# A change to a kernel

A Trainium2 kernel in Tile. Each change is traced through the code before it is run; then its result is given, and at the end why.

## The inputs

From the reference program:

~~~python
D_MODEL = 1024
BATCH = 1
SEQ = 256
DEPTH = 2
PLE_DIM = 256
DIFF_HEADS = 8
DIFF_HEAD_DIM = 64
DIFF_V_DIM = 2 * DIFF_HEAD_DIM
MLA_HEADS = 8
MLA_Q_RANK = 384
MLA_KV_RANK = 256
MLA_NOPE_DIM = 64
MLA_ROPE_DIM = 32
MLA_V_DIM = 64
ROPE_THETA = 10000.0
REL_BUCKETS = 32
REL_MAX_DIST = 128
DENSE_FF = 2816
N_EXPERTS = 8
TOP_K = 2
EXPERT_FF = 3584
EXPERT_BLOCK = 128
Q_BLOCK = 128
EPS = 1e-5
DEEPNORM_ALPHA = (2.0 * DEPTH) ** 0.25
DEEPNORM_BETA = (8.0 * DEPTH) ** -0.25
N_DENSE = (DEPTH + 1) // 2
N_MOE = DEPTH // 2
DIFF_Q_COLS = DIFF_HEADS * 2 * DIFF_HEAD_DIM
DIFF_K_COLS = DIFF_HEADS * 2 * DIFF_HEAD_DIM
DIFF_V_COLS = DIFF_HEADS * DIFF_V_DIM
GATE_COLS = 2 * D_MODEL
IN_SIZES = (DIFF_Q_COLS, DIFF_K_COLS, DIFF_V_COLS, MLA_Q_RANK, MLA_KV_RANK, MLA_ROPE_DIM, GATE_COLS)
IN_SPLIT_IDX = [sum(IN_SIZES[:j + 1]) for j in range(len(IN_SIZES) - 1)]
IN_COLS = sum(IN_SIZES)
kernel_name = "hybrid_diffattn_mla_gated_moe_deepnorm"
~~~

The reference program's inputs, by name, type and shape:

~~~text
x: float32 [1, 256, 1024]
p: float32 [2, 1, 256, 256]
positions: int32 [1, 256]
rel_bias_table: float32 [32, 8]
w_in: float32 [2, 1024, 5792]
b_gate: float32 [2, 2048]
lambda_q1: float32 [2, 64]
lambda_k1: float32 [2, 64]
lambda_q2: float32 [2, 64]
lambda_k2: float32 [2, 64]
diff_subln_g: float32 [2, 128]
mla_q_norm_g: float32 [2, 384]
w_uq: float32 [2, 384, 768]
mla_kv_norm_g: float32 [2, 256]
w_ukv: float32 [2, 256, 1024]
w_branch_diff: float32 [2, 1024, 1024]
w_branch_mla: float32 [2, 512, 1024]
w_out: float32 [2, 1024, 1024]
ln_mix_g: float32 [2, 1024]
ln_mix_b: float32 [2, 1024]
dense_w1: float32 [1, 1024, 2816]
dense_w3: float32 [1, 1024, 2816]
dense_w2: float32 [1, 2816, 1024]
router_w: float32 [1, 1024, 8]
expert_w1: float32 [1, 8, 1024, 3584]
expert_w3: float32 [1, 8, 1024, 3584]
expert_w2: float32 [1, 8, 3584, 1024]
w_ple_gate: float32 [2, 1024, 1024]
w_ple_proj: float32 [2, 256, 1024]
ln_ffn_g: float32 [2, 1024]
ln_ffn_b: float32 [2, 1024]
~~~

## The kernel

This version passes the check below. Parts that the changes do not touch are left out, as marked.

~~~python
import contextlib
import math
import numpy as np
import concourse.bass as bass
import concourse.tile as tile
from concourse import mybir
from concourse.masks import make_identity
F32 = mybir.dt.float32
F32R = mybir.dt.float32r
BF16 = mybir.dt.bfloat16
I32 = mybir.dt.int32
U32 = mybir.dt.uint32
AF = mybir.ActivationFunctionType
OP = mybir.AluOpType
AX = mybir.AxisListType
PSUM = bass.MemoryType.PSUM
D = 1024
T = 256
DEPTH = 2
KC = D // 128
H = 8
FF = 2816
NE = 8
EF = 3584
EPS = 1e-5
ALPHA = (2.0 * DEPTH) ** 0.25
# ... lines 27 to 30 left out
C_DQ, C_DK, C_DV, C_CQ, C_G = 0, 1024, 2048, 3072, 3744
BLK = (slice(0, 128), slice(128, 384))
MM_BUFS = 4
RAW_BUFS = 4
XRAW_BUFS = 2
HI_BUFS, XHI_BUFS = 3, 2
LO_BUFS, XLO_BUFS = 2, 2
MH_BUFS = 5
LCAP, SCAP = 128, 64
# ... lines 40 to 43 left out
    for _ in range(n):
# ... lines 45 to 49 left out
def shape_consts():
# ... lines 51 to 57 left out
    lo = np.array([np.min(n[bucket == i]) for i in b], np.float64)
    hi = np.array([np.max(n[bucket == i]) for i in b], np.float64)
    lo[0], hi[31] = -big, big
    c = np.zeros((128, 18), np.float32)
    c[:, 0] = np.tile(lo, 4)
    c[:, 1] = np.tile(hi, 4)
    c[:, 2:18] = inv[None, :]
    return c
class Net:
    def __init__(self, tc, ins, consts, out, tap=None):
        self.tc, self.nc, self.i, self.c, self.out = tc, tc.nc, ins, consts, out
        self.rsum = {}
# ... lines 70 to 76 stand in the diff
            raw = self.xp.tile([128, 2048], F32, name="raw", tag="xraw", bufs=XRAW_BUFS)
        else:
            raw = self.wp.tile([128, 2048], F32, name="raw", tag="raw", bufs=RAW_BUFS)
        self.turn += 1
        self.nc.sync.dma_start(raw[:, :a * b].rearrange("p (a b) -> p a b", a=a), src)
        return raw
    def parts(self, raw, a, b):
        nc = self.nc
        hi = self.wp.tile([128, 2048], F32R, name="whi", tag="whi", bufs=HI_BUFS)
        lo = self.wp.tile([128, 2048], F32R, name="wlo", tag="wlo", bufs=LO_BUFS)
        step = max(1, self.width // b) * b
        for c0 in range(0, a * b, step):
            s = slice(c0, min(c0 + step, a * b))
            self.latest = nc.scalar.copy(hi[:, s], raw[:, s])
            with self.after(self.hold.pop() if self.hold else None):
                nc.vector.tensor_tensor(lo[:, s], raw[:, s], hi[:, s], op=OP.subtract)
        return [[t[:, k * b:(k + 1) * b] for k in range(a)] for t in (hi, lo)]
    def stream(self, src, a, b):
        return self.parts(self.fetch(src, a, b), a, b)
    @staticmethod
    def rows(w, k0, nk, c0, ncol):
        return w[k0 * 128:(k0 + nk) * 128, c0:c0 + ncol].rearrange("(k p) n -> p k n", p=128)
    def mm3(self, ps, sh, sl, mh, ml, first, last):
        mm = self.nc.tensor.matmul
        mm(ps, sh, ml, start=first, stop=False)
        mm(ps, sh, mh, start=False, stop=False)
        mm(ps, sl, mh, start=False, stop=last)
    def after(self, i):
        return self.tc.issue_after(i.ins) if i else contextlib.nullcontext()
    def split(self, hi, lo, src):
        self.nc.scalar.copy(hi, src)
        self.nc.vector.tensor_tensor(lo, src, hi, op=OP.subtract)
    def rsqrt(self, y, s, n, d):
        nc = self.nc
        a = self.sp.tile([128, 16], F32, name="na", tag="na", bufs=3)[:, :n]
        nc.vector.tensor_scalar(a, s, -0.5 / d, -0.5 * EPS, op0=OP.mult, op1=OP.add)
        nc.vector.tensor_scalar(y.bitcast(I32), a.bitcast(I32), -0.5, RSQRT_MAGIC, op0=OP.mult, op1=OP.add)
        t = self.sp.tile([128, 16], F32, name="nt", tag="nt", bufs=3)[:, :n]
        for _ in range(3):
            if n == 1:
                nc.vector.scalar_tensor_tensor(t, y, a, y, op0=OP.mult, op1=OP.mult)
            else:
                nc.vector.tensor_tensor(t, y, y, op=OP.mult)
                nc.vector.tensor_tensor(t, t, a, op=OP.mult)
            nc.vector.scalar_tensor_tensor(y, t, 1.5, y, op0=OP.add, op1=OP.mult)
# ... lines 122 to 125 left out
        self.ident = cp.tile([128, 128], F32, name="ident")
# ... lines 127 to 135 left out
        for r0, nr, nm in ((0, 6, "mla_q_norm_g"), (6, 4, "mla_kv_norm_g"), (10, 2, "diff_subln_g")):
# ... lines 137 to 145 left out
        for c0 in (0, 256):
# ... lines 147 to 152 left out
        for a, nm in enumerate(("lambda_q1", "lambda_q2", "lambda_k1", "lambda_k2")):
# ... lines 154 to 169 left out
    def rope_tables(self):
        nc, cp, i = self.nc, self.cp, self.i
        with self.tc.tile_pool(name="rope", reuse_waits="tile", bufs=1) as rp:
# ... lines 173 to 205 left out
            self.cs = cp.tile([128, 2, 2, 16], F32, name="cs")
# ... lines 207 to 214 left out
        self.bias = self.bp.tile([128, H, 384], F32, name="bias")
# ... lines 216 to 221 left out
        parts = self.bparts = []
# ... lines 223 to 230 left out
        ih_, fh_ = (bp.tile([128, 768], F32, name=nm, tag="ed", bufs=2) for nm in ("bpi", "bpf"))
# ... lines 232 to 248 left out
    def bias_unit(self, u):
        nc, bp, fl = self.nc, self.mp, self.bpos
        lo, hi = self.cst[:, 0:1], self.cst[:, 1:2]
        qb, ng, k0, g0 = (0, 32, 320, 8 * u) if u < 4 else (1, 64, 256, 8 * (u - 4))
# ... lines 253 to 257 left out
        nc.vector.tensor_scalar(mx, d, lo, hi, op0=OP.max, op1=OP.min)
        nc.vector.tensor_tensor(oh, d, mx, op=OP.is_equal)
        ps = self.ap.tile([128, 512], F32, name="bps", tag="at")
# ... lines 261 to 266 left out
        if u in (3, 11):
            for c0 in ((0,) if u == 3 else (256,)):
                nc.gpsimd.affine_select(out=self.bias[:, :, c0:c0 + 128], in_=self.bias[:, :, c0:c0 + 128],
                                        pattern=[[0, H], [-1, 128]], compare_op=OP.is_ge, fill=NEG, base=0,
                                        channel_multiplier=1)
    def transpose_x(self, tb, cs=(0, 1)):
        nc = self.nc
        for k0 in (4 * c for c in cs):
            ps = self.ap.tile([128, 4, 128], F32, name="xps", tag="at")
            for k in range(4):
                nc.tensor.transpose(ps[:, k, :], self.x[:, tb, (k0 + k) * 128:(k0 + k + 1) * 128], self.ident)
            self.split(self.xh[:, k0:k0 + 4, tb * 128:(tb + 1) * 128],
                       self.xl[:, k0:k0 + 4, tb * 128:(tb + 1) * 128], ps)
    def new_xt(self):
        self.x2 = self.tp.tile([128, KC, 2, T], F32R, name="x2", tag="x2")
# ... lines 282 to 333 stand in the diff
            kk = k0 + k
            self.mm3(ps, lhs[0][:, kk, s], lhs[1][:, kk, s], hv[k], lv[k], kk == 0, kk == ntot - 1)
    def ws(self, ps, hv, lv, a, nk, rhs):
        cs = slice(a * 128, (a + 1) * 128)
        for k in range(nk):
            self.mm3(ps, hv[k][:, cs], lv[k][:, cs], rhs[0][:, k, :], rhs[1][:, k, :], k == 0, k == nk - 1)
    def wide(self, ps, hv, lv, a, nk, x2):
        mm = self.nc.tensor.matmul
        cs = slice(a * 128, (a + 1) * 128)
        both = ps.rearrange("p a b -> p (a b)")
        for k in range(nk):
            end = k == nk - 1
            hi = (both, hv[k][:, cs], x2[:, k].rearrange("p a b -> p (a b)"))
            lo = (ps[:, 0], lv[k][:, cs], x2[:, k, 0])
            for m, one in enumerate((lo, hi) if end else (hi, lo)):
                mm(*one, start=k == 0 and m == 0, stop=end and m == 1)
    def mixer(self, l):
        nc, i = self.nc, self.i
        w_in = i["w_in"][l]
        mp, sp = self.mp, self.sp
        xt = (self.xh, self.xl)
        first = l == 0
# ... lines 356 to 358 left out
        for c0, n in ((C_CQ, 384), (C_CQ + 384, 288)):
            pss = [self.mmp.tile([128, 512], F32, name="cps", tag="mm")[:, :n] for _ in range(2)]
            for k0 in (0, 4):
                hv, lv = self.ready.pop() if self.ready else self.stream(self.rows(w_in, k0, 4, c0, n), 4, n)
# ... lines 363 to 367 left out
        for j, (c0, n) in enumerate(((0, 384), (384, 288))):
# ... lines 369 to 371 left out
        for tb in range(2):
# ... lines 373 to 377 left out
        for tb in range(2):
# ... lines 379 to 411 left out
        vm = mp.tile([128, 2, H, 64], F32, name="vm", tag="vm")
# ... lines 413 to 419 left out
        hv, lv = self.stream(self.rows(i["w_ukv"][l], 0, 2, 0, 1024), 2, 1024)
# ... lines 421 to 431 left out
        for tb in range(2):
# ... lines 433 to 460 left out
        st = self.mla_scores(0, qt, kt)
# ... lines 462 to 473 left out
        gt = mp.tile([128, 2, 2 * D], F32, name="gt", tag="gt")
# ... lines 475 to 479 left out
                self.bg = mp.tile([128, 512], F32, name="bg", bufs=2)
# ... lines 481 to 493 left out
        st = self.diff_scores(l, 0, dq, dk)
        for h in range(H):
            e, rc = st
            if h + 1 < H:
                st = self.diff_scores(l, h + 1, dq, dk)
            pt = self.probs_t(e[:, 0])
            gates((h + 4) % 8)
            self.diff_out(h, pt, rc, v, oa, oss)
            if h % 4 == 3:
# ... lines 503 to 505 left out
                self.rsqrt(rv, ov, 8, 128)
# ... lines 507 to 509 left out
                for a in (0, 2):
                    ps = self.ap.tile([128, 2, T], F32, name="otp", tag="at")
                    for hh in range(2):
                        for tb in range(2):
                            nc.tensor.transpose(ps[:, hh, tb * 128:(tb + 1) * 128], oa[:, tb, h0 + a + hh, :], self.ident)
                    hs = slice(h0 + a, h0 + a + 2)
                    nc.scalar.mul(oth[:, hs], ps, self.sg[:, l:l + 1])
                    nc.vector.scalar_tensor_tensor(otl[:, hs], ps, self.sg[:, l:l + 1], oth[:, hs], op0=OP.mult, op1=OP.subtract)
        self.tap(f"oa{l}", oa)
        for g in (2, 3, 0, 1):
# ... lines 520 to 525 stand in the diff
        def branch(c, g, nm, lhs, ks):
            pss = [self.mmp.tile([128, 512], F32, name=nm, tag="mm") for _ in range(2)]
            gs = slice(g * D + c * 512, g * D + (c + 1) * 512)
            for k0 in range(0, ks, 4):
                hv, lv = self.stream(self.rows(i[("w_branch_diff", "w_branch_mla")[g]][l], k0, 4, c * 512, 512), 4, 512)
                for tb in range(2):
                    self.xs(pss[tb], hv, lv, k0, 4, tb, ks, lhs)
            for tb in range(2):
                nc.vector.tensor_tensor(gt[:, tb, gs], gt[:, tb, gs], pss[tb], op=OP.mult)
        def merged(c):
            cs = slice(c * 512, (c + 1) * 512)
            for tb in range(2):
                m = gt[:, tb, cs]
                nc.vector.tensor_tensor(m, m, gt[:, tb, D + c * 512:D + (c + 1) * 512], op=OP.add)
                ps = self.mmp.tile([128, 4, 128], F32, name="mtp", tag="mm")
                for q in range(4):
                    nc.tensor.transpose(ps[:, q, :], m[:, q * 128:(q + 1) * 128], self.ident)
                ts = slice(tb * 128, (tb + 1) * 128)
                self.split(mh[:, 4 * c:4 * c + 4, ts], ml[:, 4 * c:4 * c + 4, ts], ps)
        def wout(k0, g):
            return self.stream(self.rows(i["w_out"][l], k0, 4, g * 512, 512), 4, 512)
        branch(0, 1, "bbp", (obh, obl), 4)
        branch(0, 0, "bap", (oth, otl), KC)
        branch(1, 1, "bbp", (obh, obl), 4)
        merged(0)
        branch(1, 0, "bap", (oth, otl), KC)
        for g in range(2):
            w = wout(0, g)
            for tb in range(2):
                self.xs(acc[tb][g], *w, 0, 4, tb, KC, (mh, ml))
# ... lines 556 to 565 stand in the diff
        t = sp.tile([128, 4, 16], F32, name="rk", bufs=2)
        tt(t[:, 0], kr[:, 0:16], cos, op=OP.mult)
        tt(t[:, 1], kr[:, 16:32], sin, op=OP.mult)
        tt(t[:, 2], kr[:, 0:16], sin, op=OP.mult)
        tt(t[:, 3], kr[:, 16:32], cos, op=OP.mult)
        kd = ka[:, :, 64:96]
        tt(kd[:, :, 0:16], t[:, 0:1].to_broadcast([128, H, 16]), t[:, 1:2].to_broadcast([128, H, 16]), op=OP.subtract)
# ... lines 573 to 575 left out
        u = sp.tile([128, 4, H, 16], F32, name="rq", bufs=1)
# ... lines 577 to 582 left out
    def mla_scores(self, h, qt, kt):
        nc, sp = self.nc, self.sp
# ... lines 585 to 609 left out
    def diff_scores(self, l, h, dq, dk):
        nc, mp, sp = self.nc, self.mp, self.sp
        e = mp.tile([128, 2, 384], F32, name="ed", tag="ed", bufs=2)
# ... lines 613 to 615 left out
        for m in range(2):
# ... lines 617 to 625 left out
            for b, r in enumerate(BLK):
                self.exp = nc.scalar.activation(e[:, m, r], e[:, m, r], AF.Exp, bias=mx[:, m, b:b + 1],
                                                accum_out=sm[:, m, b:b + 1])
# ... lines 629 to 634 left out
    def diff_out(self, h, st, rc, v, oa, oss):
        o = self.av(st, v[:, :, h, :], 128, [(oa[:, b, h, :], rc[:, 0, b:b + 1]) for b in range(2)])
        for b in range(2):
            self.nc.scalar.activation(o[:, 2 + b, :], oa[:, b, h, :], AF.Square, accum_out=oss[:, h, b:b + 1])
    def probs_t(self, e):
        nc = self.nc
        pt = self.ap.tile([128, 4, 128], F32, name="ptp", tag="at")
        for j in range(3):
            nc.tensor.transpose(pt[:, j, :], e[:, j * 128:(j + 1) * 128], self.ident)
        st = self.mp.tile([128, 3, 128], F32, name="pts", tag="pts", bufs=2)
        nc.scalar.copy(st, pt[:, 0:3, :])
        return st
    def av(self, st, v, n, dst):
        nc = self.nc
        o = self.ap.tile([128, 4, 128], F32, name="avp", tag="at")
        nc.tensor.matmul(o[:, 0, :n], st[:, 0, :], v[:, 0, :], start=True, stop=True)
        nc.tensor.matmul(o[:, 1, :n], st[:, 1, :], v[:, 0, :], start=True, stop=False)
        nc.tensor.matmul(o[:, 1, :n], st[:, 2, :], v[:, 1, :], start=False, stop=True)
# ... lines 653 to 676 stand in the diff
    def gate_add(self, pr, pss, g):
        nc = self.nc
        for tb in range(2):
            gs = slice(g * 512, (g + 1) * 512)
            sg = self.mp.tile([128, 512], F32, name="plsg", tag="mh", bufs=3)
            nc.scalar.activation(sg, pss[tb], AF.Sigmoid)
            nc.vector.tensor_tensor(pr[:, tb, gs], pr[:, tb, gs], sg, op=OP.mult)
            nc.vector.scalar_tensor_tensor(self.x[:, tb, gs], self.x[:, tb, gs], ALPHA, pr[:, tb, gs],
                                           op0=OP.mult, op1=OP.add)
    def gate_ps(self):
        return [self.mmp.tile([128, 512], F32, name="plps", tag="mm") for _ in range(2)]
    def gate_mm(self, pss, w, n, tbs=(0, 1)):
        for tb in tbs:
            self.xs(pss[tb], *w, 4 * (n % 2), 4, tb, KC, (self.xh, self.xl))
    def ple_gate(self, l, pr):
        for g in range(2):
            pss = self.gate_ps()
# ... lines 694 to 696 left out
    def dense(self, j):
        nc, i, mp = self.nc, self.i, self.mp
        w1, w3, w2 = (i[k][j] for k in ("dense_w1", "dense_w3", "dense_w2"))
        blocks = [(c0, min(512, FF - c0)) for c0 in range(0, FF, 512)]
        acc = [[self.ap.tile([128, 512], F32, name="dacc", tag="at") for _ in range(2)] for _ in range(2)]
        def up(w, c0, n):
            pss = [self.mmp.tile([128, 512], F32, name="hps", tag="mm")[:, :n] for _ in range(2)]
            nk = 2048 // n
            for k0 in range(0, KC, nk):
                hv, lv = self.stream(self.rows(w, k0, nk, c0, n), nk, n)
# ... lines 707 to 719 left out
        def down(c0, n, hh, hl, between=None):
            r0 = c0 // 128
            w = [self.stream(self.rows(w2, r0 + q, 2, 0, D), 2, D) for q in range(0, n // 128, 2)]
            for tb in range(2):
                s = slice(tb * 128, (tb + 1) * 128)
                for q in range(n // 128):
                    for c in range(2):
                        cs = slice(c * 512, (c + 1) * 512)
                        hv, lv = w[q // 2]
# ... lines 729 to 735 left out
        prev, last = None, []
        for c0, n in blocks:
            pa = up(w1, c0, n)
            hs = []
            for tb in range(2):
                h = mp.tile([128, 512], F32, name="hf", bufs=4)
                nc.scalar.activation(h[:, :n], pa[tb], AF.Silu)
                hs.append(h)
            t = turned(prev[2], prev[1]) if prev else None
            pb = up(w3, c0, n)
            for tb in range(2):
                nc.vector.tensor_tensor(hs[tb][:, :n], hs[tb][:, :n], pb[tb], op=OP.mult)
            if prev:
# ... lines 749 to 757 stand in the diff
        self.first = []
    def route_tables(self):
        nc, rp = self.nc, self.rp
        self.io = rp.tile([128, 128], F32, name="io")
        nc.gpsimd.iota(self.io, pattern=[[1, 128]], base=0, channel_multiplier=0, allow_small_or_imprecise_dtypes=True)
        self.place = rp.tile([128, NP, 2], F32, name="place")
        nc.gpsimd.iota(self.place, pattern=[[1, NP], [NP, 2]], base=0, channel_multiplier=0,
                       allow_small_or_imprecise_dtypes=True)
        self.ut = self.mp.tile([128, 2, 128], BF16, name="ut")
        nc.gpsimd.memset(self.ut, 1.0)
        nc.gpsimd.affine_select(out=self.ut[:, 0, :], in_=self.ut[:, 0, :], pattern=[[1, 128]], compare_op=OP.is_gt,
                                fill=0.0, base=0, channel_multiplier=-1)
# ... lines 770 to 857 stand in the diff
        i8 = mp.tile([128, 2, 8], U32, name="i8")
        f8 = mp.tile([128, 2, 8], F32, name="f8")
        for tb in range(2):
            nc.vector.max(v8[:, tb], lg[:, tb])
        for tb in range(2):
            nc.vector.max_index(i8[:, tb], v8[:, tb], lg[:, tb])
        nc.vector.tensor_copy(f8, i8)
        eq = mp.tile([128, 2, 2, NE], F32, name="eq")
        m = mp.tile([128, 2, NE], F32, name="mem")
        self.mb = mp.tile([128, 2, NE], BF16, name="memb")
        nc.vector.tensor_tensor(eq, f8[:, :, 0:2, None].to_broadcast([128, 2, 2, NE]),
                                self.io[:, None, None, :NE].to_broadcast([128, 2, 2, NE]), op=OP.is_equal)
        nc.vector.tensor_tensor(self.mb, eq[:, :, 0], eq[:, :, 1], op=OP.add)
        nc.vector.tensor_tensor(m, eq[:, :, 0], eq[:, :, 1], op=OP.add)
        gg = mp.tile([128, 2, 2], F32, name="gg")
        nc.vector.tensor_tensor(gg[:, :, 1:2], v8[:, :, 1:2], v8[:, :, 0:1], op=OP.subtract)
        return m, gg, eq
    def counts(self):
        nc, ut, mb = self.nc, self.ut, self.mb
        ps = self.ap.tile([128, 512], F32, name="rkp", tag="at")
# ... lines 878 to 888 left out
    def rank(self, ps):
        nc, mp, rp = self.nc, self.mp, self.rp
        st = self.rst = mp.tile([128, 6, NE], F32, name="rst")
# ... lines 892 to 909 left out
        nc, mp, st = self.nc, self.mp, self.rst
# ... lines 911 to 916 left out
        for tb in range(2):
# ... lines 918 to 928 left out
        for tb in range(2):
# ... lines 930 to 945 left out
    def two(self, ps, st, mh, ml, first, last):
        mm = self.nc.tensor.matmul
        mm(ps, st, ml, start=first, stop=False)
        mm(ps, st, mh, start=False, stop=last)
    def plan(self, jobs):
        blocks = [(m, c0, min(1024, EF - c0)) for m in range(len(jobs)) for c0 in range(0, EF, 1024)]
        steps, prev = [], None
        for bi, (m, c0, n) in enumerate(blocks):
# ... lines 954 to 963 left out
        self.blocks, self.steps = self.plan(self.jobs)
        self.raws, self.expert = [], {}
        for _ in range(ahead):
            self.more()
    def more(self):
        t = len(self.raws)
        if t >= len(self.steps):
            return
        kind, bi, mat, k0, nk = self.steps[t]
        m, c0, n = self.blocks[bi]
        if m not in self.expert:
            q, role, _ = self.jobs[m]
            self.expert[m] = self.nc.values_load(self.meta[0:1, 2 * q + role:2 * q + role + 1],
                                                 engines=[mybir.EngineType.SP], min_val=0, max_val=NE - 1)
        if kind == "up":
            nm, r, c0 = ("expert_w1", "expert_w3")[mat], k0, c0
        else:
            nm, r, c0, n = "expert_w2", c0 // 128 + k0, 0, D
        w = self.i[nm][self.j][bass.ds(self.expert[m], 1), r * 128:(r + nk) * 128, c0:c0 + n]
        self.raws.append((self.fetch(w.rearrange("o (k p) n -> p (o k) n", p=128), nk, n), nk, n))
    def side(self, name, dt, turn, own, extra):
# ... lines 985 to 1001 stand in the diff
        mid, end = ({s: [] for s in range(len(steps) + 8)} for _ in range(2))
        first, last = {}, {}
        for s, (kind, bi, mat, k0, nk) in enumerate(steps):
            first.setdefault((kind, bi, mat), s)
            last[kind, bi, mat] = s
        self.his, self.los = [], []
        gs, ups, hid, accs, turn = {}, {}, {}, {}, {}
        def new_g(q):
            gs[q] = mp.tile([128, KC, 3, 128], F32R, name="g", bufs=2)
        order = list(dict.fromkeys(q for q, _, _ in self.jobs))
# ... lines 1012 to 1017 stand in the diff
            s0 = first["up", bi, 0]
            mid[s0 - 6].append(lambda q=q: self.select(q))
            mid[s0].append(lambda q=q: new_g(q))
            for x in range(4):
                end[s0 + x].append(lambda q=q, x=x: self.gather(gs[q], q, (2 * x, 2 * x + 1), wide))
        for bi, (m, c0, n) in enumerate(blocks):
            small, nb = self.jobs[m][2], n // 512
            s1, s3 = last["up", bi, 0], last["up", bi, 1]
            d0 = first["down", bi, 0]
            if small:
                for mat, s in ((0, s1), (1, s3)):
                    mid[s + 1].append(lambda bi=bi, mat=mat: self.lift(ups, hid, bi, mat))
            else:
                mid[s1 + 1].append(lambda bi=bi: self.gated(ups, hid, bi))
                mid[s3 + 1].append(lambda bi=bi: self.product(ups, hid, bi))
            if bi + 1 < len(blocks):
# ... lines 1034 to 1040 stand in the diff
                mid[t + (1 if short else 2)].append(lambda bi=bi: self.turn_mult(turn, bi))
                mid[t + (2 if short else 3)].append(lambda bi=bi: self.turn_small(turn, bi))
            else:
                mid[t + 1].append(lambda bi=bi: self.turn_large(turn, bi))
            if c0 + n == EF:
                d1 = last["down", bi, 0]
                over = m == len(self.jobs) - 1
                mid[max(d1 - 3, d0)].append(lambda m=m: self.sel_t(accs, m))
                x, y, z = (d1, d1, d1) if over else (d1 + 1, d1 + 1, d1 + 2)
                (end if over else mid)[x].append(lambda m=m: self.acc_split(accs, m))
                for part in range(1 if over else 4):
                    end[y if over else y + part].append(
                        lambda m=m, part=part, over=over: self.combine(accs, m, range(4) if over else (part,), done if over else None))
        ah, al = HI_BUFS + XHI_BUFS - 1, LO_BUFS + XLO_BUFS - 1
# ... lines 1055 to 1058 left out
        for s, (kind, bi, mat, k0, nk) in enumerate(steps):
# ... lines 1060 to 1064 left out
            m, c0, n = blocks[bi]
            q, role, small = self.jobs[m]
            hi, lo = self.his[s], self.los[s]
            if kind == "up":
                if k0 == 0:
                    ups[bi, mat] = [self.mmp.tile([128, 512], F32, name="mps", tag="mm") for _ in range(n // 512)]
                g = gs[q]
                for k in range(nk):
                    kk = k0 + k
                    for c in range(n // 512):
                        w = [t[:, k * n + c * 512:k * n + (c + 1) * 512] for t in (hi, lo)]
                        ends = kk == 0, kk == KC - 1
                        if small:
                            self.two(ups[bi, mat][c], g[:, kk, 1], *w, *ends)
                        else:
                            self.mm3(ups[bi, mat][c], g[:, kk, 0], g[:, kk, 2], *w, *ends)
            else:
# ... lines 1082 to 1096 stand in the diff
        return self.mp.tile([128, 512], F32, name="mh", bufs=self.mh)
    def lift(self, ups, hid, bi, mat):
        out = []
        for ps in ups.pop((bi, mat)):
            h = self.hidden()
            self.nc.scalar.copy(h, ps)
            out.append(h)
        hid.setdefault(bi, []).append(out)
    def gated(self, ups, hid, bi):
        hid[bi] = []
        for ps in ups.pop((bi, 0)):
            h = self.hidden()
            self.nc.scalar.activation(h, ps, AF.Silu)
            hid[bi].append(h)
    def product(self, ups, hid, bi):
        for h, ps in zip(hid[bi], ups.pop((bi, 1))):
            self.nc.vector.tensor_tensor(h, h, ps, op=OP.mult)
    def turn_pe(self, hid, turn, bi):
        nc = self.nc
        small = self.jobs[self.blocks[bi][0]][2]
        hs = hid.pop(bi)
        turn[bi] = {"ps": []}
# ... lines 1119 to 1131 left out
        for ps in turn[bi]["ps"]:
# ... lines 1133 to 1136 left out
        for s, ps in zip(turn[bi]["s"], turn[bi]["ps"]):
            self.nc.vector.tensor_tensor(s, s, ps[:, 1], op=OP.mult)
    def turn_small(self, turn, bi):
        hh = self.mp.tile([128, 2, 4, 128], F32R, name="hi", tag="hi", bufs=2)
        for n, s in enumerate(turn[bi]["s"]):
            self.split(hh[:, n, :, :SCAP], hh[:, n, :, SCAP:], s)
        turn[bi] = {"st": (hh,)}
    def turn_large(self, turn, bi):
        hh, hl = (self.mp.tile([128, 2, 4, 128], F32R, name=nm, tag=nm, bufs=2) for nm in ("hi", "lo"))
        for n, ps in enumerate(turn[bi]["ps"]):
            self.split(hh[:, n], hl[:, n], ps)
        turn[bi] = {"st": (hh, hl)}
    def sel_t(self, accs, m):
        q, _, small = self.jobs[m]
        st = accs[m]["st"] = self.mp.tile([128, T], F32R, name="selt", bufs=2)
        ps = self.ap.tile([128, 512], F32, name="stp", tag="at")
        c0 = LCAP * small
        for tb in range(2):
            self.nc.tensor.transpose(ps[:, tb * 128:(tb + 1) * 128], self.sel[:, tb, q, c0:c0 + 128].bitcast(F32), self.ident)
        self.nc.scalar.copy(st, ps[:, :T])
    def acc_split(self, accs, m):
        yh, yl = (self.mp.tile([128, D], F32R, name=nm, tag=nm, bufs=2) for nm in ("hi", "lo"))
        for c in range(2):
            self.split(yh[:, c * 512:(c + 1) * 512], yl[:, c * 512:(c + 1) * 512], accs[m]["acc"][c])
        accs[m]["y"] = yh, yl
    def combine(self, accs, m, parts, done):
        nc = self.nc
        q, role, _ = self.jobs[m]
        st, (yh, yl) = accs[m]["st"], accs[m]["y"]
        for part in parts:
            tb, c = part // 2, part % 2
            cs = slice(c * 512, (c + 1) * 512)
            ps = self.ap.tile([128, 512], F32, name="cbp", tag="at")
            nc.tensor.matmul(ps, st[:, tb * 128:(tb + 1) * 128], yh[:, cs], start=True, stop=False)
            nc.tensor.matmul(ps, st[:, tb * 128:(tb + 1) * 128], yl[:, cs], start=False, stop=True)
            kw = {"accum_out": self.rsum[tb][:, c:c + 1]} if done else {}
            gate = self.info[:, 2 + tb, 2 * q + role:2 * q + role + 1]
# ... lines 1174 to 1181 stand in the diff
            self.run(self.finish)
        over = nc.values_load(self.meta[0:1, 2 * NE:], min_val=0, max_val=T)
        with tc.If(over > 0):
            for r in (0, 1, 2, NP, NP + 1, NP + 2):
                q, role = r % NP, r // NP
                cap = SCAP if role else LCAP
                n = nc.values_load(self.meta[0:1, NE + 2 * q + role:NE + 2 * q + role + 1], min_val=0, max_val=T)
                with tc.If(n > cap):
                    for tb in range(2):
                        nc.vector.tensor_scalar(self.sel[:, tb, q, :LCAP], self.io, float(cap),
                                                self.info[:, tb, 2 * q + role:2 * q + role + 1],
                                                op0=OP.add, op1=OP.is_equal)
                    self.begin(j, [(q, role, 0)])
                    self.run(None, False)
                    for tb in range(2):
# ... lines 1197 to 1204 stand in the diff
        return tc.tile_pool(name=name, bufs=1, reuse_waits="tile", **kw)
    with pool("const") as cp, pool("small") as sp, pool("weights") as wp, \
            tc.tile_pool(name="mm", bufs=MM_BUFS, space=PSUM) as mmp, tc.tile_pool(name="at", bufs=8 - MM_BUFS, space=PSUM) as ap:
        n.cp, n.sp, n.wp, n.mmp, n.ap = cp, sp, wp, mmp, ap
        with pool("bias") as n.bp, pool("xt") as n.tp:
            for l in range(DEPTH):
                with pool("mix") as n.mp:
                    if l == 0:
                        n.start()
# ... lines 1214 to 1222 stand in the diff
                        n.norm_and_transpose("ln_ffn", l)
                        n.tap(f"x{2 * l + 1}", n.x)
        l = 1
# ... lines 1226 to 1232 stand in the diff
                with pool("experts") as n.mp:
                    n.moe()
                n.xp = None
_INS = ["x", "p", "positions", "rel_bias_table", "w_in", "b_gate", "lambda_q1", "lambda_k1", "lambda_q2", "lambda_k2",
        "diff_subln_g", "mla_q_norm_g", "w_uq", "mla_kv_norm_g", "w_ukv", "w_branch_diff", "w_branch_mla", "w_out",
        "ln_mix_g", "ln_mix_b", "dense_w1", "dense_w3", "dense_w2", "router_w", "expert_w1", "expert_w3", "expert_w2",
        "w_ple_gate", "w_ple_proj", "ln_ffn_g", "ln_ffn_b"]
# ... lines 1240 to 1256 left out
~~~

## The check

Each version is built for the chip and then run in the instruction-level simulator with its race detector on. The run must end, and the outputs must be finite and agree with the reference within bounds. A version can fail by a data race, a semaphore race, a deadlock, NaN or inf, wrong values, a read of memory that it has not written, or a refusal by the build. The simulator fills memory that was never written with NaN and refuses most reads of bytes that still belong to an earlier tile. Tile gives a tile its slot at its first write; tiles of one tag take their slots in the order in which the code first writes them, while other ready work may be reordered; a deadlock over slots is found when the kernel is built.

## Change 1, to the kernel above

~~~diff
--- before.py
+++ after.py
@@ -70,7 +70,7 @@
         self.hold, self.first = [], []
         self.ready = []
         self.xp, self.turn, self.width = None, 0, 1024
-        self.mh, self.manual, self.lv = 3, False, {}
+        self.mh = 3
         self.tap = tap or (lambda name, ap: None)
     def fetch(self, src, a, b):
         if self.xp is not None and self.turn % (RAW_BUFS + XRAW_BUFS) < XRAW_BUFS:
@@ -282,52 +282,60 @@
         self.xh, self.xl = self.x2[:, :, 0], self.x2[:, :, 1]
     def load_gb(self, nm, l, pool, **kw):
         t = pool.tile([128, 2, D], F32, name="gb", **kw)
+        return self.fill_gb(nm, l, t)
+    def fill_gb(self, nm, l, t):
         for n, k in enumerate("gb"):
             s = self.i[f"{nm}_{k}"]
             self.nc.gpsimd.dma_start(t[:, n], bass.AP(tensor=s.tensor, offset=s.offset + l * D, ap=[[0, 128], [1, D]]))
         return t[:, 0], t[:, 1]
-    def finish(self, tb):
-        if tb == 0:
-            self.last = self.load_gb("ln_ffn", 1, self.mp, tag="g", bufs=2)
-            self.fu = self.mp.tile([128, 2, D], F32, name="fu", tag="g", bufs=2)
-        def store(tb, c):
-            cs = slice(c * 512, (c + 1) * 512)
-            self.nc.sync.dma_start(self.out[0, tb * 128:(tb + 1) * 128, cs], self.fu[:, tb, cs])
-        self.layernorm(tb, *self.last, self.fu, store, self.fu)
+    def finish_load(self):
+        self.last = self.load_gb("ln_ffn", 1, self.mp, tag="g", bufs=2)
+    def finish(self):
+        g, b = self.last
+        self.fu = self.mp.tile([128, 2, D], F32, name="fu", tag="g", bufs=2)
+        for tb in range(2):
+            self.ln_start(tb, g, self.fu)
+        self.ln_root(0, 2)
+        for tb in range(2):
+            for c in range(2):
+                cs = slice(c * 512, (c + 1) * 512)
+                self.ln_scale(tb, b, self.fu, c, self.fu)
+                self.nc.sync.dma_start(self.out[0, tb * 128:(tb + 1) * 128, cs], self.fu[:, tb, cs])
     def residual(self, tb, c, ps, f):
         xv = self.x[:, tb, c * 512:(c + 1) * 512]
         if c == 0:
             self.rsum[tb] = self.sp.tile([128, 2], F32, name="rsum", bufs=2)
         self.nc.vector.scalar_tensor_tensor(xv, xv, f, ps, op0=OP.mult, op1=OP.add,
                                             accum_out=self.rsum[tb][:, c:c + 1])
-    def layernorm(self, tb, g, b, u, after, out=None):
+    def layernorm(self, tb, g, b, u, after):
         self.ln_start(tb, g, u)
-        self.ln_end(tb, b, u, after, out)
-    def ln_start(self, tb, g, u):
+        with self.after(self.first[1] if self.first else None):
+            self.ln_root(tb)
+        for c in range(2):
+            i = self.ln_scale(tb, b, u, c)
+            if tb == 0:
+                self.hold = [i] * 4
+            after(tb, c)
+    def ln_start(self, tb, g, u, tag="mh"):
         nc, sp = self.nc, self.sp
         r = self.x[:, tb]
         s = self.rsum[tb]
         nm = sp.tile([128, 1], F32, name="lnm", bufs=2)
-        v = sp.tile([128, 1], F32, name="lv", bufs=2)
-        w = self.mp.tile([128, D], BF16, name="lnw", tag="mh", bufs=self.mh)
+        if tb == 0:
+            self.lv = sp.tile([128, 2], F32, name="lv", bufs=2)
+            self.ly = sp.tile([128, 2], F32, name="ly", bufs=2)
+        w = self.mp.tile([128, D], BF16, name="lnw", tag=tag, bufs=self.mh if tag == "mh" else 2)
         nc.vector.tensor_scalar(nm, s[:, 0:1], s[:, 1:2], -1.0 / D, op0=OP.add, op1=OP.mult)
         with self.after(self.first[0] if tb and self.first else None):
-            nc.scalar.activation(w, r, AF.Square, bias=nm, accum_out=v)
+            nc.scalar.activation(w, r, AF.Square, bias=nm, accum_out=self.lv[:, tb:tb + 1])
         nc.vector.scalar_tensor_tensor(u[:, tb], r, nm, g, op0=OP.add, op1=OP.mult)
-        self.lv[tb] = v
-    def ln_end(self, tb, b, u, after, out=None):
-        nc = self.nc
-        y = self.sp.tile([128, 1], F32, name="ly", bufs=2)
-        u, r = u[:, tb], self.x[:, tb]
-        out = r if out is None else out[:, tb]
-        with self.after(self.first[1] if self.first else None):
-            self.rsqrt(y, self.lv[tb], 1, D)
-        for c in range(2):
-            cs = slice(c * 512, (c + 1) * 512)
-            i = nc.vector.scalar_tensor_tensor(out[:, cs], u[:, cs], y, b[:, cs], op0=OP.mult, op1=OP.add)
-            if tb == 0 and out is r and not self.manual:
-                self.hold = [i] * 4
-            after(tb, c)
+    def ln_root(self, tb, n=1):
+        self.rsqrt(self.ly[:, tb:tb + n], self.lv[:, tb:tb + n], n, D)
+    def ln_scale(self, tb, b, u, c, out=None):
+        cs = slice(c * 512, (c + 1) * 512)
+        out = self.x if out is None else out
+        return self.nc.vector.scalar_tensor_tensor(out[:, tb, cs], u[:, tb, cs], self.ly[:, tb:tb + 1], b[:, cs],
+                                                   op0=OP.mult, op1=OP.add)
     def xs(self, ps, hv, lv, k0, nk, tb, ntot, lhs):
         s = slice(tb * 128, (tb + 1) * 128)
         for k in range(nk):
@@ -520,6 +528,7 @@
             gs = slice(g * 512, (g + 1) * 512)
             with self.tc.issue_after(self.exp.ins):
                 nc.scalar.activation(gt[:, :, gs], gt[:, :, gs], AF.Sigmoid)
+        self.ple_load(l)
         mh = mp.tile([128, KC, T], F32R, name="mh", tag="dq")
         ml = mp.tile([128, KC, T], F32R, name="ml", tag="dk")
         acc = [[self.ap.tile([128, 512], F32, name="yo", tag="at") for _ in range(2)] for _ in range(2)]
@@ -556,10 +565,26 @@
             if g == 0:
                 merged(1)
         w = [wout(4, g) for g in range(2)]
-        for tb in range(2):
-            for g in range(2):
-                self.xs(acc[tb][g], *w[g], 4, 4, tb, KC, (mh, ml))
-                self.residual(tb, g, acc[tb][g], ALPHA)
+        gbu = mp.tile([128, 2, 2, D], F32, name="gbu", tag="gt")
+        g, b = self.fill_gb("ln_mix", l, gbu[:, 0])
+        u = gbu[:, 1]
+        with self.tc.manual_schedule():
+            for tb in range(2):
+                for c in range(2):
+                    self.xs(acc[tb][c], *w[c], 4, 4, tb, KC, (mh, ml))
+            self.ple_product()
+            for c in range(2):
+                self.residual(0, c, acc[0][c], ALPHA)
+            self.ln_start(0, g, u, "bg")
+            self.residual(1, 0, acc[1][0], ALPHA)
+            self.ln_root(0)
+            self.ln_scale(0, b, u, 0)
+            self.residual(1, 1, acc[1][1], ALPHA)
+            self.ln_start(1, g, u, "bg")
+            self.ln_scale(0, b, u, 1)
+            self.ln_root(1)
+            for c in range(2):
+                self.ln_scale(1, b, u, c)
     def rope(self, tb, kr, qa, ka):
         tt, sp = self.nc.vector.tensor_tensor, self.sp
         cos, sin = (self.cs[:, s, tb, :] for s in (0, 1))
@@ -653,24 +678,33 @@
         nc.scalar.mul(dst[0][0], o[:, 0, :n], dst[0][1])
         nc.vector.tensor_scalar(dst[1][0], o[:, 1, :n], dst[1][1], None, op0=OP.mult)
         return o
-    def ple_proj(self, l):
-        nc, i = self.nc, self.i
-        pt = self.mp.tile([128, 2, 256], F32, name="pt")
-        nc.gpsimd.dma_start(pt, i["p"][l, 0].rearrange("(t p) c -> p t c", p=128))
-        pth = self.mp.tile([128, 2, T], F32R, name="pth")
-        ptl = self.mp.tile([128, 2, T], F32R, name="ptl")
+    def ple_load(self, l):
+        nc, mp = self.nc, self.mp
+        pt = mp.tile([128, 2, 256], F32, name="pt", tag="vm")
+        nc.gpsimd.dma_start(pt, self.i["p"][l, 0].rearrange("(t p) c -> p t c", p=128))
+        w = self.fetch(self.rows(self.i["w_ple_proj"][l], 0, 2, 0, D), 2, D).rearrange("p (a b) -> p a b", a=2)
+        wph, wpl = (mp.tile([128, 2, D], F32R, name=nm, tag=tag) for nm, tag in (("wph", "t1"), ("wpl", "t2")))
+        for k in range(2):
+            self.split(wph[:, k], wpl[:, k], w[:, k])
+        pth, ptl = (mp.tile([128, 2, T], F32R, name=nm, tag="ed", bufs=2) for nm in ("pth", "ptl"))
         ps = self.ap.tile([128, 2, T], F32, name="ptps", tag="at")
         for k in range(2):
             for tb in range(2):
                 nc.tensor.transpose(ps[:, k, tb * 128:(tb + 1) * 128], pt[:, tb, k * 128:(k + 1) * 128], self.ident)
-        self.first = [nc.scalar.copy(pth, ps), nc.vector.tensor_tensor(ptl, ps, pth, op=OP.subtract)]
+        self.split(pth, ptl, ps)
+        self.ple = (wph, wpl), (pth, ptl)
+    def ple_product(self):
+        w, p = self.ple
+        self.prs = {}
+        for tb in range(2):
+            for g in range(2):
+                ps = self.prs[tb, g] = self.mmp.tile([128, 512], F32, name="prps", tag="mm")
+                gs = slice(g * 512, (g + 1) * 512)
+                self.xs(ps, [w[0][:, k, gs] for k in range(2)], [w[1][:, k, gs] for k in range(2)], 0, 2, tb, 2, p)
+    def ple_out(self):
         pr = self.mp.tile([128, 2, D], F32, name="pr")
-        hv, lv = self.stream(self.rows(i["w_ple_proj"][l], 0, 2, 0, D), 2, D)
-        for tb in range(2):
-            for g in range(2):
-                ps = self.mmp.tile([128, 512], F32, name="prps", tag="mm")
-                self.xs(ps, [w[:, g * 512:(g + 1) * 512] for w in hv], [w[:, g * 512:(g + 1) * 512] for w in lv], 0, 2, tb, 2, (pth, ptl))
-                nc.scalar.copy(pr[:, tb, g * 512:(g + 1) * 512], ps)
+        for (tb, g), ps in self.prs.items():
+            self.nc.scalar.copy(pr[:, tb, g * 512:(g + 1) * 512], ps)
         return pr
     def gate_tile(self, l, n):
         return self.rows(self.i["w_ple_gate"][l], 4 * (n % 2), 4, (n // 2) * 512, 512), 4, 512
@@ -749,9 +783,9 @@
                 down(prev[0], prev[1], *t, (lambda: last.extend(turned(hs, n))) if c0 + n == FF else None)
             prev = (c0, n, hs)
         down(prev[0], prev[1], *last)
-    def norm_and_transpose(self, nm, l, u=None, gb=None):
-        u = self.mp.tile([128, 2, D], F32, name="lnu") if u is None else u
-        g, b = gb or self.load_gb(nm, l, self.mp, tag="gb")
+    def norm_and_transpose(self, nm, l):
+        u = self.mp.tile([128, 2, D], F32, name="lnu")
+        g, b = self.load_gb(nm, l, self.mp, tag="gb")
         self.new_xt()
         for tb in range(2):
             self.layernorm(tb, g, b, u, lambda tb, c: self.transpose_x(tb, (c,)))
@@ -770,88 +804,56 @@
         self.fold = rp.tile([128, 64], F32, name="fold")
     def before_moe(self, l, xp):
         nc, mp, rp, j = self.nc, self.mp, self.rp, l // 2
-        self.hold, self.first, self.manual = [], [], True
-        g, b = self.load_gb("ln_mix", l, rp, tag="sel")
-        u = rp.tile([128, 2, D], F32, name="lnu", tag="xtl")
-        pt = mp.tile([128, 2, 256], F32, name="pt")
-        nc.gpsimd.dma_start(pt, self.i["p"][l, 0].rearrange("(t p) c -> p t c", p=128))
+        self.hold, self.first = [], []
         rw = mp.tile([128, KC, NE], F32, name="rw")
         nc.gpsimd.dma_start(rw, self.rows(self.i["router_w"][j], 0, KC, 0, NE))
         self.route_tables()
-        raws = [self.fetch(self.rows(self.i["w_ple_proj"][l], 0, 2, 0, D), 2, D)]
-        raws += [self.fetch(*self.gate_tile(l, n)) for n in range(3)]
+        raws = [self.fetch(*self.gate_tile(l, n)) for n in range(4)]
+        self.xp, self.turn = xp, 0
+        rwh, rwl = (mp.tile([128, KC, NE], F32R, name=nm) for nm in ("rwh", "rwl"))
+        self.split(rwh, rwl, rw)
         nc.vector.tensor_tensor(self.fold, self.ident[:, 0:64], self.ident[:, 64:128], op=OP.add)
-        wph, wpl = (mp.tile([128, 2, D], F32R, name=nm) for nm in ("wph", "wpl"))
-        self.split(wph, wpl, raws[0].rearrange("p (a b) -> p a b", a=2))
-        raws.append(self.fetch(*self.gate_tile(l, 3)))
-        pth, ptl = (mp.tile([128, 2, T], F32R, name=nm) for nm in ("pth", "ptl"))
-        pps = self.ap.tile([128, 2, T], F32, name="ptps", tag="at")
-        for k in range(2):
-            for tb in range(2):
-                nc.tensor.transpose(pps[:, k, tb * 128:(tb + 1) * 128], pt[:, tb, k * 128:(k + 1) * 128], self.ident)
-        rwh, rwl = (mp.tile([128, KC, NE], F32R, name=nm) for nm in ("rwh", "rwl"))
-        pr = mp.tile([128, 2, D], F32, name="pr")
         self.new_xt()
-        todo = []
-        def proj(tb, g):
-            ps = self.mmp.tile([128, 512], F32, name="prps", tag="mm")
-            gs = slice(g * 512, (g + 1) * 512)
-            self.xs(ps, [wph[:, k, gs] for k in range(2)], [wpl[:, k, gs] for k in range(2)], 0, 2, tb, 2, (pth, ptl))
-            todo.append((pr[:, tb, gs], ps))
-        def out():
-            while todo:
-                nc.scalar.copy(*todo.pop(0))
-        self.ln_start(0, g, u)
-        self.ln_end(0, b, u, lambda tb, c: None)
-        self.ln_start(1, g, u)
-        nc.scalar.copy(pth, pps)
-        self.ln_end(1, b, u, lambda tb, c: None)
-        self.split(rwh, rwl, rw)
         self.transpose_x(0)
         self.transpose_x(1)
-        nc.vector.tensor_tensor(ptl, pps, pth, op=OP.subtract)
         self.tap(f"x{2 * l}", self.x)
         rps = self.ap.tile([128, 512], F32, name="rps", tag="at")
         for k in range(KC):
             self.mm3(rps[:NE, :T], rwh[:, k], rwl[:, k], self.xh[:, k, :], self.xl[:, k, :], k == 0, k == KC - 1)
-        m, gg, eq = self.choose(rps, lambda: proj(0, 0))
+        his, los = ([self.side(nm, F32R, n, own, extra) for n in range(4)]
+                    for nm, own, extra in (("whi", HI_BUFS, XHI_BUFS), ("wlo", LO_BUFS, XLO_BUFS)))
+        for n in range(2):
+            nc.scalar.copy(his[n], raws[n])
+        pr = self.ple_out()
+        for n in range(2, 4):
+            nc.scalar.copy(his[n], raws[n])
+        m, gg, eq = self.choose(rps)
+        nc.scalar.activation(gg[:, :, 1:2], gg[:, :, 1:2], AF.Exp)
         cps = self.counts()
-        out()
-        proj(0, 1)
         self.rank(cps)
-        self.xp, self.turn = xp, 0
+        for n in range(4):
+            nc.vector.tensor_tensor(los[n], raws[n], his[n], op=OP.subtract)
         self.begin(j)
-        gw = self.parts(raws[1], 4, 512)
-        out()
-        proj(1, 0)
-        proj(1, 1)
-        nc.scalar.activation(gg[:, :, 1:2], gg[:, :, 1:2], AF.Exp)
-        out()
-        pss = self.gate_ps()
-        self.gate_mm(pss, gw, 0)
+        gws = [[[t[n][:, k * 512:(k + 1) * 512] for k in range(4)] for t in (his, los)] for n in range(4)]
+        pss = [self.gate_ps() for _ in range(2)]
+        for n in range(4):
+            self.gate_mm(pss[n // 2], gws[n], n)
         self.places(cps, m, gg, eq)
         self.sel = rp.tile([128, 2, NP, 256], F32R, name="sel", tag="sel")
         self.select(0)
         self.xth = rp.tile([128, 2, D], F32R, name="xth")
         self.xtl = rp.tile([128, 2, D], F32R, name="xtl", tag="xtl")
-        gw = self.parts(raws[2], 4, 512)
         for tb in range(2):
             self.split(self.xth[:, tb], self.xtl[:, tb], self.x[:, tb])
-        self.gate_mm(pss, gw, 1)
-        gw = self.parts(raws[3], 4, 512)
-        self.gate_add(pr, pss, 0)
-        pss = self.gate_ps()
-        self.gate_mm(pss, gw, 2)
-        self.gate_mm(pss, self.parts(raws[4], 4, 512), 3)
-        self.gate_add(pr, pss, 1)
-    def choose(self, rps, while_here):
+        for g in range(2):
+            self.gate_add(pr, pss[g], g)
+    def choose(self, rps):
         nc, mp = self.nc, self.mp
         lt = mp.tile([NE, T], F32, name="lt")
         nc.vector.tensor_copy(lt, rps[:NE, :T])
         ps = self.ap.tile([128, 2, 256], F32, name="rtp", tag="at")
         for tb in range(2):
             nc.tensor.transpose(ps[:, tb, :NE], lt[:, tb * 128:(tb + 1) * 128], self.ident[:NE, :NE])
-        while_here()
         lg = mp.tile([128, 2, NE], F32, name="lg")
         nc.vector.tensor_copy(lg, ps[:, :, :NE])
         v8 = mp.tile([128, 2, 8], F32, name="v8")
@@ -985,17 +987,22 @@
         if turn % (own + extra) < extra:
             return self.xp.tile([128, 2048], dt, name=name, tag="x" + name, bufs=extra)
         return self.wp.tile([128, 2048], dt, name=name, tag=name, bufs=own)
+    def halves(self, s):
+        n = 2 if s >= len(self.steps) - 2 else 1
+        return [slice(k * 2048 // n, (k + 1) * 2048 // n) for k in range(n)]
     def cast_hi(self, s):
         if s < len(self.steps):
             raw, a, b = self.raws[s]
             hi = self.side("whi", F32R, s, HI_BUFS, XHI_BUFS)
-            self.nc.scalar.copy(hi, raw)
+            for p in self.halves(s):
+                self.nc.scalar.copy(hi[:, p], raw[:, p])
             self.his.append(hi)
     def cast_lo(self, s):
         if s < len(self.steps):
             raw, a, b = self.raws[s]
             lo = self.side("wlo", F32R, s, LO_BUFS, XLO_BUFS)
-            self.nc.vector.tensor_tensor(lo, raw, self.his[s], op=OP.subtract)
+            for p in self.halves(s):
+                self.nc.vector.tensor_tensor(lo[:, p], raw[:, p], self.his[s][:, p], op=OP.subtract)
             self.los.append(lo)
     def run(self, done=None, pairs=True):
         nc, mp, steps, blocks = self.nc, self.mp, self.steps, self.blocks
@@ -1012,6 +1019,8 @@
         wide = LCAP + SCAP if pairs else LCAP
         new_g(order[0])
         self.gather(gs[order[0]], order[0], range(KC), wide)
+        if done:
+            mid[len(steps) - 16].append(self.finish_load)
         for a, q in enumerate(order[1:]):
             m = [x for x, job in enumerate(self.jobs) if job[0] == q][0] - 1
             bi = [x for x, blk in enumerate(blocks) if blk[0] == m][2]
@@ -1034,7 +1043,7 @@
                 t = last["up", bi + 1, 0]
                 short = blocks[bi + 1][2] == 512
             else:
-                t, short = first["down", bi - 1, 0] + 1, True
+                t, short = first["down", bi - 1, 0], True
             end[t].append(lambda bi=bi: self.turn_pe(hid, turn, bi))
             if small:
                 mid[t + 1].append(lambda bi=bi: self.turn_silu(turn, bi))
@@ -1082,15 +1091,15 @@
                 if c0 == 0 and k0 == 0:
                     accs[m] = {"acc": [self.ap.tile([128, 512], F32, name="macc", tag="at") for _ in range(2)]}
                 st = turn[bi]["st"]
-                for c in range(2):
-                    for k in range(2):
-                        r = k0 + k
-                        w = [t[:, k * D + c * 512:k * D + (c + 1) * 512] for t in (hi, lo)]
-                        ends = c0 + r == 0, c0 // 128 + r == EF // 128 - 1
-                        if small:
-                            self.two(accs[m]["acc"][c], st[0][:, r // 4, r % 4], *w, *ends)
-                        else:
-                            self.mm3(accs[m]["acc"][c], st[0][:, r // 4, r % 4], st[1][:, r // 4, r % 4], *w, *ends)
+                order = [(c, k) for k in range(2) for c in range(2)]
+                for c, k in (order if len(self.halves(s)) == 2 else sorted(order)):
+                    r = k0 + k
+                    w = [t[:, k * D + c * 512:k * D + (c + 1) * 512] for t in (hi, lo)]
+                    ends = c0 + r == 0, c0 // 128 + r == EF // 128 - 1
+                    if small:
+                        self.two(accs[m]["acc"][c], st[0][:, r // 4, r % 4], *w, *ends)
+                    else:
+                        self.mm3(accs[m]["acc"][c], st[0][:, r // 4, r % 4], st[1][:, r // 4, r % 4], *w, *ends)
             for f in end[s]:
                 f()
     def hidden(self):
@@ -1174,8 +1183,7 @@
             nc.vector.scalar_tensor_tensor(self.x[:, tb, cs], ps, gate, self.x[:, tb, cs],
                                            op0=OP.mult, op1=OP.add, **kw)
         if done:
-            for tb in range(2):
-                done(tb)
+            done()
     def moe(self):
         nc, tc, j = self.nc, self.tc, self.j
         with tc.manual_schedule():
@@ -1197,8 +1205,8 @@
                         for c in range(2):
                             nc.vector.tensor_reduce(self.rsum[tb][:, c:c + 1], self.x[:, tb, c * 512:(c + 1) * 512],
                                                     op=OP.add, axis=AX.X)
-            for tb in range(2):
-                self.finish(tb)
+            self.finish_load()
+            self.finish()
 def body(tc, ins, consts, out, tap=None):
     n = Net(tc, ins, consts, out, tap)
     def pool(name, **kw):
@@ -1214,9 +1222,10 @@
                     n.mixer(l)
                 if l % 2 == 0:
                     with pool("ffn") as n.mp:
-                        gb = n.load_gb("ln_mix", l, n.mp, tag="gb")
-                        pr = n.ple_proj(l)
-                        n.norm_and_transpose("ln_mix", l, None, gb)
+                        n.new_xt()
+                        for tb in range(2):
+                            n.transpose_x(tb)
+                        pr = n.ple_out()
                         n.tap(f"x{2 * l}", n.x)
                         n.ple_gate(l, pr)
                         n.dense(l // 2)
@@ -1226,7 +1235,7 @@
         with pool("route") as n.rp:
             with pool("xraw") as xp:
                 with pool("pre") as n.mp, tc.manual_schedule():
-                    n.tp, n.width = n.mp, 2048
+                    n.tp = n.mp
                     n.before_moe(l, xp)
                 n.mh = MH_BUFS
                 n.rsum = {tb: sp.tile([128, 2], F32, name=f"rsl{tb}") for tb in range(2)}
~~~

### Trace

1. Hunks in order.
- `__init__`: drops `manual`, `lv`.
- `fill_gb` split out; `finish_load`/`finish` (tag `g`); `layernorm` cut into `ln_start`/`ln_root`/`ln_scale`; `lv`, `ly` become [128,2].
- `mixer`: calls `ple_load` before `acc`.
- `mixer` tail: `gbu` (tag `gt`), manual block with `ple_product` (tag `mm`) and the layer norm (`lnw` on tag `bg`).
- `ple_load` (tags `vm`, `t1`, `t2`, `ed`, `raw`, `at`), `ple_product`, `ple_out`.
- `norm_and_transpose` loses two arguments.
- `before_moe`: four raws, `his`/`los` via `side`, four gate PSUM tiles; `choose` loses its callback.
- `halves`, split casts.
- `finish_load` at `mid[len(steps) - 16]`.
- Last turn one step earlier.
- Down-matmul order in the last two steps.
- `done()`, overflow branch, `body`; `width` stays 1024.

2. `ple_load`. Do its slots free up? `pt` is 2 KiB under `vm` (4 KiB), whose MLA use precedes the diff heads. `pth`, `ptl` are 2 KiB each under `ed` (3 KiB, bufs=2); the last `e` is read by `probs_t` of head 7, and no printed line takes `ed` again before `ple_product`. `ptps` takes one `at` bank and is freed by `self.split(pth, ptl, ps)`, before the four `acc` tiles claim all four. The raw holds 2×1024 = 2048 columns, all written. The earlier users of `t1`, `t2` are left out, so neither their lifetime nor the `mix` total can be formed. Operands: GpSimd only issues a DMA; the PSUM reads are ScalarE and VectorE with one PSUM input.

3. `gbu`: 2×2×1024×4 = 16384 bytes, equal to `gt` (2×2048×4). One slot, so the DMA in `fill_gb` waits for the last reader of `gt`, the transposes in `merged(1)`, which need nothing from `gbu`. `gbu[:, 0]` is [128,2,D]; gain and bias fill it. `u = gbu[:, 1]` is written per `tb` by `ln_start` before `ln_scale` reads it.

4. Manual block on VectorE, in order: residual(0,0) allocates `rsum[0]`, residual(0,1) fills column 1, `nm` reads both. ScalarE Square writes `lv[:, 0:1]`. residual(1,0) allocates `rsum[1]` (second of 2 slots). `ln_root(0)` reads `lv[:, 0:1]` only and writes `ly[:, 0:1]`. Is `rsum[1]` complete for `ln_start(1)`? `self.residual(1, 1, ...)` is the line just above it. `ln_root(1)` follows the Square into `lv[:, 1:2]`. `ln_scale(0, b, u, 0)` overwrites `x[:, 0, :512]` after Square and the `u` product read it; Tile tracks that write-after-read. `lnw` is 1024×2 = 2 KiB, the size of `bg` (512×4), with bufs=2 matching.

5. `prs`: four `mm` tiles, MM_BUFS = 4, live past the end of `mixer`. Does any `mm` tile get written before `ple_out` drains them? Layer 0: `new_xt`, `transpose_x` (tag `at`), then `ple_out`, then `gate_ps`. Layer 1: `transpose_x`, `rps` (tag `at`), then `ple_out`; `choose` and `counts` use `at`; `gate_ps` comes later. `mmp` is opened in the outermost `with`, so it outlives `mix`. Each tile is one bank, `xs(..., 0, 2, tb, 2, p)` gives start at kk=0 and stop at kk=1. By their data the ScalarE copies depend only on finished matmuls and a free `pr`; in layer 1's manual region they also stand behind the ScalarE copies written before them, none of which needs an `mm` tile, so no cycle forms.

6. `before_moe` slots. The four fetches run while `self.xp` is None: four `raw` slots of RAW_BUFS = 4. `self.xp` is set before `side` is called. `his`: n % 5 < 2 gives `xwhi` for n = 0, 1 and `whi` for 2, 3 (of 3). `los`: n % 4 < 2 gives `xwlo` for 0, 1 and `wlo` for 2, 3 (of 2). All eight fit together. `begin(j)` fetches turns 0, 1 into `xraw`, later ones into `raw`, freed by the four subtractions written just above it, which do not wait on those fetches. `gate_mm(pss[n // 2], gws[n], n)`: n = 0, 1 give k 0..3, 4..7 of columns 0..511; n = 2, 3 the same for 512..1023, matching `gate_tile`.

7. Moved reads there. `x` arrives normalised from step 4, so the removed norm is replaced. `Exp` on `gg[:, :, 1:2]` follows its writer in `choose` and precedes `places`. `xth`/`xtl` read `x` before `gate_add` rewrites it. `sel` and `xtl` simply lose their earlier tenants. `self.first` now stays empty, making those `after` contexts null; they were ordering hints, not data waits.

8. `finish_load` at len−16, tag `g`, two slots of 12 KiB (8×3×128×4); `gb` is 8 KiB. Are both slots busy? Every step moves 2048 columns, so a 1024 block has 8 up and 4 down steps, the 512 block 4 and 2: 42 per job. The last `new_g` is at the third block of the job before that `q`'s first job, over 42 steps from the end, and the previous `g` finishes its ups with that job. At len−16 only the last `g` is live. `fu` then takes that slot after the final up matmul, about six steps from the end. In the overflow branch `finish_load` and `finish` follow `run`, and `finish` writes `fu`, not `x`.

9. `finish`: both `ln_start` calls fill `lv[:, 0:2]` before `ln_root(0, 2)`, which takes the `n != 1` branch with [128,2] operands. `ln_scale` works in place on `fu[:, tb, cs]`; four DMAs cover 256×1024.

10. Last turn at `t = first["down", bi - 1, 0]`. Is `hid[bi]` ready? `product` or the second `lift` sits at `mid[s3 + 1]`; `turn_pe` at `end[t]` needs t ≥ s3+1. The body of `plan` is left out. The printed offsets (turn finished 2 steps after the last w1 step of a short block, which has 2 w3 steps) fit ups followed by the previous block's downs, giving t = s3+1, with `mid` before `end` in one step. `turn_small` at t+2 or `turn_large` at t+1 takes the second `hi`/`lo` slot while block bi−1's tile is read through t+3; the previous job's `yh`/`yl` were combined two blocks earlier. `acc_split` at d1 finds bi−1's slot free.

11. `halves`: the last two steps are downs with c0 = 3072, r = 0..3. Slices 0:1024 and 1024:2048 equal k = 0, 1. Order (0,0),(1,0),(0,1),(1,1) alternates two separate `acc` banks; no start flag fires since c0 + r > 0, and stop fires at 24 + 3 = 27 for each bank. The Trainium skill, PSUM — Partial Sum Buffer, limits the clearing by `first_mm` to its own bank, so the groups stay independent. Other steps use `sorted(order)`, the old order.

12. Weighing. No printed line yields a race, an unwritten read or a slot cycle. Possible but unseen: `mix` space and lifetimes of `t1`/`t2` (a refusal or build deadlock), then the step order in `plan`. The riskiest new access is the four `prs` banks held across pool exits, closed by `pr = self.ple_out()` standing before every later `mm` tile. The version should pass.

Verdict before the run: it passes the check (chance of passing: 77 in 100).

### Result

The version passed the check. It also gave the right result on a Trainium2 chip.

## Why change 1 passed

A near version deadlocked:

~~~text
DeadlockException: Deadlock detected!
Tile g_13863 (needed by I-13838, BassTileConditionalBlock from kernel.py::1197) is waiting for a slot of tag 'g' (without tag= or offset=, a tile's tag is its name) of pool 'experts' (bufs=2); all of that tag's slots are held by fu_13486, gb_13483.
If the tiles on a line above must be live at the same time, raise bufs= for their tag or give some of them another tag.
  line 1261, in kernel: with tile.TileContext(nc) as tc:
~~~

From that version to this one:

~~~diff
--- before.py
+++ after.py
@@ -291,7 +291,7 @@
     def finish_load(self):
         self.last = self.load_gb("ln_ffn", 1, self.mp, tag="g", bufs=2)
-        self.fu = self.mp.tile([128, 2, D], F32, name="fu", tag="g", bufs=2)
     def finish(self):
         g, b = self.last
+        self.fu = self.mp.tile([128, 2, D], F32, name="fu", tag="g", bufs=2)
         for tb in range(2):
             self.ln_start(tb, g, self.fu)
@@ -1206,4 +1206,5 @@
                             nc.vector.tensor_reduce(self.rsum[tb][:, c:c + 1], self.x[:, tb, c * 512:(c + 1) * 512],
                                                     op=OP.add, axis=AX.X)
+            self.finish_load()
             self.finish()
 def body(tc, ins, consts, out, tap=None):
~~~

The tightest place is tag `g` in pool `experts`, bufs=2, which the gather tiles `g`, the `gb` tile and `fu` share, as they did before the change. In the near version `fu` was declared in `finish_load`, and the overflow branch called `self.finish()` alone. That call read the `gb` and rewrote the `fu` of the main run, so both stayed live up to the end of the `tc.If(over > 0)` block. Inside it, `self.run(None, False)` calls `new_g(order[0])` and needs a slot. The message names exactly this: g_13863, needed by a conditional block, waits for tag 'g' while "fu_13486, gb_13483" hold both slots.

The rule comes from the message and the code: a tile keeps its slot until its last access, and a tag with bufs=2 carries two live tiles.

This version closes it with two lines. `finish` declares its own `fu` on each call, and the overflow branch runs `self.finish_load()` before `self.finish()`. The main run's `gb` and `fu` then end with the main `finish`. In the branch each `g` is released after its job, and the new `gb` and `fu` come after the last `run`. The kernel before the change was protected the same way, by `if tb == 0:` allocating both tiles anew in every `finish(0)`. Either line alone was not run.

The trace in hindsight. The forecast was right. Step 8 decided it: it counted tag `g` and noted that `finish_load` and `finish` follow `run` in the overflow branch, without stating that fresh tiles free the slots the branch's `g` needs.

Step 8's "over 42 steps from the end" holds: `new_g` sits at block index 2 of the previous job, after two blocks' ups and one block's downs, so about 2 × 42 + 22 steps remain, the last `q` having two jobs.

Steps 2 and 10 rested on left-out lines: `t1`/`t2` lifetimes, `mix` space and the order in `plan`. The pass settles them.

To carry over. When an allocation moves out of a function that is called both before and inside a conditional block, list the tiles of that tag still accessed inside or after the block, add those the block allocates that must be live at the same time, and compare the sum with bufs: a sum above it can deadlock the build.
